# A change to a kernel

A Trainium2 kernel in Tile for eight cores. Each change is traced through the code before it is run; then its result is given, and at the end why.

## The inputs

From the reference program:

~~~python
D_MODEL = 1024
BATCH = 1
SEQ = 128
DEPTH = 2
DEC_BATCH = 1
DEC_SEQ = 256
PAST_LEN = 128
GRID_W = 64
N_MIXERS = 2
N_HYENA_LAYERS = (DEPTH + 1) // 2
N_ATTN_LAYERS = DEPTH // 2
SHORT_CONV = 3
FILTER_HIDDEN = 64
N_BANDS = 16
POS_EMB_DIM = 1 + 2 * N_BANDS
DECAY_TARGET = 1e-2
FAST_DECAY_PCT = 0.3
SLOW_DECAY_PCT = 1.5
N_HEADS = 16
HEAD_DIM = D_MODEL // N_HEADS
WIN_ROWS = 8
WIN_COLS = 16
Q_BLOCK = 128
N_GROUPS = 4
EXPERTS_PER_GROUP = 4
N_EXPERTS = N_GROUPS * EXPERTS_PER_GROUP
TOP_K = 2
D_EXPERT = 512
DEEPNORM_ALPHA = (2 * DEPTH) ** 0.25
DEEPNORM_BETA = (8 * DEPTH) ** -0.25
LN_EPS = 1e-5
kernel_name = 'hybrid_hyena_natten_hmoe_diffusion_step'
~~~

The reference program's inputs, by name, type and shape, before any split over the cores:

~~~text
x_prompt: bfloat16 [1, 128, 1024]
x_sample: bfloat16 [1, 256, 1024]
cache_k: bfloat16 [1, 1, 16, 128, 64]
cache_v: bfloat16 [1, 1, 16, 128, 64]
c: bfloat16 [1, 1024]
c_ctx: bfloat16 [1024]
w_ada: bfloat16 [2, 1024, 6144]
b_ada: bfloat16 [2, 6144]
ln_g: bfloat16 [2, 2, 1024]
ln_b: bfloat16 [2, 2, 1024]
hy_w_in: bfloat16 [1, 1024, 3072]
hy_b_in: bfloat16 [1, 3072]
hy_conv_w: bfloat16 [1, 3, 3072]
hy_conv_b: bfloat16 [1, 3072]
hy_f_w1: bfloat16 [1, 33, 64]
hy_f_b1: bfloat16 [1, 64]
hy_f_w2: bfloat16 [1, 64, 64]
hy_f_b2: bfloat16 [1, 64]
hy_f_w3: bfloat16 [1, 64, 2048]
hy_f_freq: bfloat16 [1, 64]
hy_decay: bfloat16 [1, 2048]
hy_d: bfloat16 [1, 1024]
hy_w_out: bfloat16 [1, 1024, 1024]
hy_b_out: bfloat16 [1, 1024]
na_w_qkv: bfloat16 [1, 1024, 3072]
na_b_qkv: bfloat16 [1, 3072]
na_rpb: bfloat16 [1, 16, 15, 31]
na_w_out: bfloat16 [1, 1024, 1024]
na_b_out: bfloat16 [1, 1024]
moe_w_group: bfloat16 [2, 1024, 4]
moe_b_group: bfloat16 [2, 4]
moe_w_expert: bfloat16 [2, 1024, 16]
moe_b_expert: bfloat16 [2, 16]
moe_w_up: bfloat16 [2, 16, 1024, 1024]
moe_w_down: bfloat16 [2, 16, 512, 1024]
~~~

## The kernel

This version passes the check below. Parts that the changes do not touch are left out, as marked.

~~~python
import math
import numpy as np
import ml_dtypes
import concourse.bass as bass
from concourse import mybir
BF = mybir.dt.bfloat16
F32 = mybir.dt.float32
I32 = mybir.dt.int32
ALU = mybir.AluOpType
ACTF = mybir.ActivationFunctionType
AX = mybir.AxisListType
E8 = ("core_a", "core_b", "hbm")
G8 = [list(range(8))]
ALPHA = math.sqrt(2.0)
EPS = 1e-5
TWO_PI = 2.0 * math.pi
MAGIC = 12582912.0
NEG = -1.0e30
def input_shard_spec():
    return {
        "moe_w_up": (None, E8, None, None),
        "moe_w_down": (None, E8, None, None),
    }
def _bf(a):
    return np.ascontiguousarray(a.astype(ml_dtypes.bfloat16))
def _dft(L):
    t = np.arange(L)[:, None]
    k = np.arange(L)[None, :]
    ang = 2.0 * math.pi * (k + 0.5) * t / (2 * L)
    return np.cos(ang), np.sin(ang)
def _consts():
    cS, sS = _dft(256)
    cP, sP = _dft(128)
# ... lines 34 to 43 left out
    ident = np.eye(128)
# ... lines 45 to 48 left out
    def feat(L):
        pos = np.arange(L, dtype=np.float64)[:, None]
        t = pos / (L - 1)
        bands = np.linspace(1e-4, 15, 16)
        ang = (2.0 * math.pi / L) * pos * bands
        return np.concatenate([t, np.cos(ang), -np.sin(ang)], -1), t
# ... lines 55 to 64 left out
def kernel(tc, ins, outs):
    nc = tc.nc
    ins = {k: v[:] for k, v in ins.items()}
    V, A, P, T, S = nc.vector, nc.scalar, nc.gpsimd, nc.tensor, nc.sync
    consts = [nc.inline_tensor(a, name=f"k{i}") for i, a in enumerate(_consts())]
    dft_d, id_d, mask_d, feat_d, cs_d = consts
    NOSYNC = mybir.DependencyInfo(mybir.DependencyClass.NoSync, mybir.DependencyReason.DATA)
    SYNC = mybir.DependencyInfo(mybir.DependencyClass.Sync, mybir.DependencyReason.DATA)
# ... lines 73 to 80 left out
    ):
        pid = S.partition_id()
        pidA = A.partition_id()
        pidP = P.partition_id()
        def own(n):
            return bass.ds(pid * n, n)
        def ownA(n):
            return bass.ds(pidA * n, n)
        def ownP(n):
            return bass.ds(pidP * n, n)
        def exchange(out, in_, stream=None, **kw):
            with tc.collective(replica_groups=G8, shared_outs=[out], sems=1, stream=stream) as cc:
                (r,) = cc.sems
                inc = cc.remote_dma_broadcast_einops(out, in_, remote_sem=r, **kw)
                cc.wait_inc(r, inc, acquire=[out])
        def ps(shape, dt=F32, pool=None, nm="ps"):
            pool = pool or PC
            return pool.tile(shape, dt, name=nm, tag="x")
        ident_t = W.tile([128, 128], BF, name="ident")
        ident = ident_t[:]
        prA = B.tile([18, 128], BF, name="prA")
        prF = B.tile([4, 128], BF, name="prF")
        V.memset(prF[:], 0.0)
        R_ADA = 16
        wadaA = [W.tile([128, 8, 256], BF, name=f"wadaA{l}", tag="wadaA") for l in range(2)]
        wadaB = [W.tile([128, 8, 512], BF, name=f"wadaB{l}", tag="wadaB") for l in range(2)]
        wsrc = [ins["w_ada"][l].rearrange("(t p) n -> p t n", p=128) for l in range(2)]
        featT = B.tile([33, 384], F32, name="featT", tag="mr")
        fw1 = B.tile([33, 64], BF, name="fw1")
        fw2 = B.tile([64, 64], BF, name="fw2")
        fw3 = B.tile([64, 2, 128], BF, name="fw3")
        csm = B.tile([128, 4], F32, name="csm")
        drow = B.tile([1, 128], BF, name="drow")
        decb = B.tile([128, 2, 128], BF, name="decb")
        x3 = B.tile([128, 3, 1024], BF, name="x3", tag="yrS")
        prZ = B.tile([15, 128], BF, name="prZ")
        prB = B.tile([128, 128], BF, name="prB")
        rp = B.tile([14, 128], BF, name="rp")
        ones = B.tile([128, 128], BF, name="ones")
        onesm = B.tile([128, 128], BF, name="onesm")
        S.dma_start(out=prA[0:8], in_=ins["c"][0].rearrange("(t p) -> t p", p=128))
        A.dma_start(out=ident_t[:], in_=id_d[:])
        S.dma_start(out=prA[8:16], in_=ins["c_ctx"].rearrange("(t p) -> t p", p=128))
        A.dma_start(out=prA[16:18], in_=ins["b_ada"][0][ownA(256)].rearrange("(j p) -> j p", p=128))
        for h in range(2):
            S.dma_start(out=wadaA[0][:, 4 * h : 4 * h + 4], in_=wsrc[0][:, 4 * h : 4 * h + 4, own(256)])
        A.preload_act_table_set("silu_and_others")
        S.dma_start(out=featT[:], in_=feat_d[:])
        A.dma_start(out=prF[0:1, 0:64], in_=ins["hy_f_b1"])
        S.dma_start(out=fw1[:], in_=ins["hy_f_w1"][0])
        A.dma_start(out=prF[1:2, 0:64], in_=ins["hy_f_b2"])
        A.dma_start(out=prF[2:3, 0:64], in_=ins["hy_f_freq"])
        A.dma_start(
            out=decb[:],
            in_=ins["hy_decay"][0].rearrange("(a n) -> a n", a=2)[:, ownA(128)][None].to_broadcast([128, 2, 128]),
        )
        V.memset(prB[:], 0.0)
        V.memset(rp[:], 0.0)
        V.memset(ones[:], 1.0)
        V.memset(onesm[:], 1.0 / 1024)
        chain = []
        def load(out, in_, depth=3):
            i = S.dma_start(out=out, in_=in_)
            if len(chain) >= depth:
                tc.add_manual_dep(i.ins, chain[-depth].ins.name, SYNC, reason="pace")
            chain.append(i)
            return i
        def small(out, in_):
            return S.dma_start(out=out, in_=in_)
        def big(out, in_, parts, depth=3):
            n = out.shape[1] // parts
            for i in range(parts):
                load(out[:, n * i : n * i + n], in_[:, n * i : n * i + n], depth=depth)
        R_BIN, R_CW, R_CB = 0, 3, 12
        P.dma_start(out=prZ[0:3], in_=ins["hy_b_in"][0].rearrange("(a n) -> a n", a=3)[:, ownP(128)])
        P.dma_start(out=prZ[3:12], in_=ins["hy_conv_w"][0].rearrange("j (a n) -> (j a) n", a=3)[:, ownP(128)])
        P.dma_start(out=prZ[12:15], in_=ins["hy_conv_b"][0].rearrange("(a n) -> a n", a=3)[:, ownP(128)])
        P.dma_start(out=fw2[:], in_=ins["hy_f_w2"][0])
        P.dma_start(out=csm[:], in_=cs_d[:])
        P.dma_start(out=fw3[:], in_=ins["hy_f_w3"][0].rearrange("k (a n) -> k a n", a=2)[:, :, ownP(128)])
        P.dma_start(out=drow[:], in_=ins["hy_d"][:, ownP(128)])
        R_LNG, R_LNB, R_HBO, R_NBO, R_QKV, R_AB0, R_AB1 = 0, 32, 64, 72, 80, 83, 87
        P.dma_start(out=prB[0:32], in_=ins["ln_g"].rearrange("l s (t p) -> (l s t) p", p=128))
        P.dma_start(out=prB[32:64], in_=ins["ln_b"].rearrange("l s (t p) -> (l s t) p", p=128))
        P.dma_start(out=prB[64:72], in_=ins["hy_b_out"][0].rearrange("(t p) -> t p", p=128))
        P.dma_start(out=prB[72:80], in_=ins["na_b_out"][0].rearrange("(t p) -> t p", p=128))
        P.dma_start(out=prB[80:83], in_=ins["na_b_qkv"][0].rearrange("(a n) -> a n", a=3)[:, ownP(128)])
        P.dma_start(out=prB[83:87], in_=ins["b_ada"][0, 2048:6144][ownP(512)].rearrange("(j p) -> j p", p=128))
        P.dma_start(out=prB[87:89], in_=ins["b_ada"][1, 0:2048][ownP(256)].rearrange("(j p) -> j p", p=128))
        P.dma_start(out=prB[89:93], in_=ins["b_ada"][1, 2048:6144][ownP(512)].rearrange("(j p) -> j p", p=128))
        win = W.tile([128, 8, 3, 128], BF, name="win", tag="win")
        def load_win(a):
            load(
                win[:, :, a],
                ins["hy_w_in"][0].rearrange("(t p) (a n) -> p t a n", p=128, a=3)[:, :, a, own(128)],
            )
        load(x3[:, 2], ins["x_prompt"][0])
        load_win(2)
        load(x3[:, 0:2], ins["x_sample"][0].rearrange("(t p) d -> p t d", p=128))
        load_win(1)
        load_win(0)
        big(wadaB[0], wsrc[0][:, :, 2048:6144][:, :, own(512)], 2)
        dft = W.tile([128, 2560], BF, name="dft", tag="dft")
        load(dft[:], dft_d[:])
        F_S = dft[:, 0:1024].rearrange("p (i t k) -> p i t k", i=2, t=2)
        I_S = dft[:, 1024:2048].rearrange("p (i t k) -> p i t k", i=2, t=2)
        F_P = dft[:, 2048:2304].rearrange("p (i k) -> p i k", i=2)
        I_P = dft[:, 2304:2560].rearrange("p (i k) -> p i k", i=2)
        xo = [B.tile([32, 1024], BF, name="xoS", tag="yfS"), B.tile([16, 1024], BF, name="xoP", tag="yfP")]
        small(xo[0][:], ins["x_sample"][0][own(32)])
        small(xo[1][:], ins["x_prompt"][0][own(16)])
        for h in range(2):
            small(
# ... lines 194 to 196 left out
        wr = [B.tile([128, 8, 20], BF, name=f"wr{l}") for l in range(2)]
        br = [B.tile([1, 20], BF, name=f"br{l}") for l in range(2)]
        def load_router(l):
            small(wr[l][:, :, 0:4], ins["moe_w_group"][l].rearrange("(t p) n -> p t n", p=128))
            small(wr[l][:, :, 4:20], ins["moe_w_expert"][l].rearrange("(t p) n -> p t n", p=128))
            small(br[l][:, 0:4], ins["moe_b_group"][l : l + 1])
            small(br[l][:, 4:20], ins["moe_b_expert"][l : l + 1])
        wout = [W.tile([128, 8, 1024], BF, name=f"wout{l}", tag="wout") for l in range(2)]
        big(wout[0], ins["hy_w_out"][0].rearrange("(t p) n -> p t n", p=128), 4)
        load_router(0)
        wup = [W.tile([128, 2, 8, 1024], BF, name=f"wup{l}", tag=f"wup{l}") for l in range(2)]
        wdn = [W.tile([128, 2, 4, 1024], BF, name=f"wdn{l}", tag="wdn") for l in range(2)]
        def load_up(l, e):
            big(wup[l][:, e], ins["moe_w_up"][l, e].rearrange("(t p) n -> p t n", p=128), 8)
        def load_dn(l):
            for e in range(2):
                big(wdn[l][:, e], ins["moe_w_down"][l, e].rearrange("(t p) n -> p t n", p=128), 4)
        load_up(0, 0)
        rpd = nc.dram_tensor("rpd", [14, 64 * 127], BF)
        load(rpd[:].rearrange("a (c n) -> a c n", n=127), rp[:, None, 0:127].to_broadcast([14, 64, 127]))
        load_up(0, 1)
        load_dn(0)
        big(wadaA[1], wsrc[1][:, :, own(256)], 2)
        big(wadaB[1], wsrc[1][:, :, 2048:6144][:, :, own(512)], 4)
        wqkv = W.tile([128, 8, 3, 128], BF, name="wqkv", tag="win")
        for a in (1, 0, 2):
            load(
                wqkv[:, :, a],
                ins["na_w_qkv"][0].rearrange("(t p) (a n) -> p t a n", p=128, a=3)[:, :, a, own(128)],
            )
        kc = B.tile([128, 2, 64], BF, name="kc")
        small(kc[:], ins["cache_k"][0, 0][own(2)].rearrange("h t d -> t h d"))
        vc = B.tile([128, 2, 64], BF, name="vc")
        small(vc[:], ins["cache_v"][0, 0][own(2)].rearrange("h t d -> t h d"))
        maskt = B.tile([128, 256], BF, name="maskt")
        small(maskt[:], mask_d[:])
        load_router(1)
        bias = B.tile([128, 2, 2, 256], BF, name="bias")
# ... lines 235 to 244 left out
        ST = []
        class Stream:
            pass
        for i, (nm, n, x_t) in enumerate((("S", 32, (0, 1)), ("P", 16, (2,)))):
# ... lines 249 to 252 left out
        sS, sP = ST
        order = (sP, sS)
        mods = [B.tile([128, 2, 6, 8], F32, name=f"mods{l}") for l in range(2)]
        scond = B.tile([128, 2, 8], BF, name="scond")
        pa_ = B.tile([128, 18], F32, name="pa_")
        pfc = B.tile([64, 4], F32, name="pfc")
        pzc = B.tile([128, 15], F32, name="pzc")
        pcb = B.tile([128, 96], F32, name="pcb")
        sc0 = B.tile([128, 2, 8], F32, name="sc0")
        dg = B.tile([128, 9, 128], BF, name="dg")
        zp = {}
        for s in order:
            for a in range(3):
                z = B.tile([128, s.N + 2], BF, name=f"zp{s.nm}{a}", tag=f"qk{s.nm}{a}")
# ... lines 267 to 269 left out
        def ada(l, parts):
            J = sum((2, 4)[q] for q in parts)
            pm = ps([128, J, 2], nm="pm")
            j0 = 0
            for q in parts:
                w = (wadaA, wadaB)[q][l]
                for j in range((2, 4)[q]):
                    for k in range(8):
                        T.matmul(pm[:, j0 + j], w[:, k, 128 * j : 128 * j + 128], scond[:, :, k], start=(k == 0), stop=(k == 7))
                j0 += (2, 4)[q]
            mm = B.tile([128, 2, J], F32, name=f"mm{l}{J}")
            b = pcb[:, R_AB1 : R_AB1 + 6] if l else (pcb[:, R_AB0 : R_AB0 + 4] if parts[0] else pa_[:, R_ADA : R_ADA + 2])
            V.tensor_tensor(mm[:], pm[:].rearrange("p j c -> p c j"), b[:, None, :].to_broadcast([128, 2, J]), ALU.add)
            mt = B.tile([128, 8, 2, J], F32, name=f"mt{l}{J}")
            exchange(mt[:].rearrange("p r c j -> p r (c j)"), mm[:].rearrange("p c j -> p (c j)"), repeat="R p f -> S p R f", stream="m")
            def spread(eng):
                j0 = 0
                for q in parts:
                    n_ = (2, 4)[q]
                    eng.tensor_copy(
                        mods[l][:, :, 2 * q : 2 * q + n_].rearrange("p c a b -> p c (a b)").rearrange("p c (r j) -> p c r j", j=n_),
                        mt[:, :, :, j0 : j0 + n_].rearrange("p r c j -> p c r j"),
                    )
                    j0 += n_
            return spread
        def lncol(base, l, s_):
            o = base + (l * 2 + s_) * 8
            return pcb[:, o : o + 8]
        def c2(col):
            return col[:, None, :].to_broadcast([128, 2, 8])
        def ln_mod(name, gcol, bcol, scale, shift):
            g2 = B.tile([128, 2, 8], BF, name=f"g2{name}")
            b2 = B.tile([128, 2, 8], BF, name=f"b2{name}")
            t = B.tile([128, 2, 8], F32, name=f"t2{name}")
            u_ = B.tile([128, 2, 8], F32, name=f"u2{name}")
            P.tensor_scalar_add(t[:], scale, 1.0)
            P.tensor_tensor(g2[:], t[:], c2(gcol), ALU.mult)
            P.tensor_tensor(u_[:], t[:], c2(bcol), ALU.mult)
            P.tensor_tensor(b2[:], u_[:], shift, ALU.add)
            return g2, b2
        def alpha_cols(name, l, s_):
            a = B.tile([128, 2, 8], F32, name=f"al{name}")
            P.tensor_scalar_mul(a[:, 0], lncol(R_LNG, l, s_), ALPHA)
            P.tensor_scalar_mul(a[:, 1], lncol(R_LNB, l, s_), ALPHA)
            return a[:, 0], a[:, 1]
        def mod(l, c):
            return mods[l][:, :, c]
        def bc(col, n):
            return col[:, :, None].to_broadcast([128, 8, n])
        hs = B.tile([128, 3, 128], BF, name="hs")
        hd = B.tile([128, 3, 128], BF, name="hd")
        K1 = B.tile([128, 3, 2, 128], BF, name="K1")
        K2 = B.tile([128, 3, 2, 128], BF, name="K2")
        h1 = B.tile([64, 384], F32, name="h1")
        h2 = B.tile([64, 384], BF, name="h2")
        dec = {}
        def x_transposed(s):
            s.px = []
            for half in range(2):
                px = ps([128, 4, s.N], BF, nm="px", pool=PM if s is sP else (PFS, PFP)[half])
                for k in range(4):
                    for t, tt in enumerate(s.xt):
                        c = 128 * (4 * half + k)
                        T.transpose(px[:, k, 128 * t : 128 * t + 128], x3[:, tt, c : c + 128], ident)
                s.px.append(px)
        fsc = B.tile([64, 1], F32, name="fsc")
        def sin_layer(pre, brow_, out, i):
            arg = B.tile([64, 384], F32, name=f"arg{i}", tag="yrP")
            V.tensor_scalar(arg[:], pre, pfc[:, brow_ : brow_ + 1], fsc[:], ALU.add, ALU.mult)
            m = B.tile([64, 384], F32, name=f"mr{i}", tag="mr")
            V.tensor_scalar(m[:], arg[:], MAGIC, None, ALU.add)
            V.scalar_tensor_tensor(arg[:], m[:], -MAGIC, arg[:], ALU.add, ALU.subtract)
            A.activation(out=out, in_=arg[:], func=ACTF.Sin, scale=-6.283185)
        def filter_taps(t):
            p3 = ps([128, 256], nm="p3")
            T.matmul(p3[:], h2[:, 128 * t : 128 * t + 128], fw3[:].rearrange("k a n -> k (a n)"), start=True, stop=True)
            hh = Q.tile([128, 256], F32, name="hh")
            V.tensor_tensor(hh[:], p3[:], dec[t][:], ALU.mult)
            if t != 1:
                V.tensor_tensor(hh[0:1, 0:128], hh[0:1, 0:128], drow[:], ALU.add)
            V.tensor_tensor(hs[:, t], hh[:, 0:128], hh[:, 128:256], ALU.add)
            V.tensor_tensor(hd[:, t], hh[:, 128:256], hh[:, 0:128], ALU.subtract)
        def filter_spectrum(f):
            pk = ps([128, 2, 128], nm="pk")
            for i, src in enumerate((hs, hd)):
                if f < 2:
                    for t in range(2):
                        T.matmul(pk[:, i], F_S[:, i, t, 128 * f : 128 * f + 128], src[:, t], start=(t == 0), stop=(t == 1))
                else:
                    T.matmul(pk[:, i], F_P[:, i], src[:, 2], start=True, stop=True)
            sc = 1.0 / 256 if f < 2 else 1.0 / 128
            A.mul(out=K1[:, f], in_=pk[:], mul=sc)
            A.mul(out=K2[:, f, 0], in_=pk[:, 1], mul=-sc)
            A.mul(out=K2[:, f, 1], in_=pk[:, 0], mul=sc)
        cf, ag = [None, None], [None, None]
        cq, lc = [None, None], []
        aq = [None, None]
        bgq_t = B.tile([128, 2, 8], F32, name="bgq")
        bgq = bgq_t[:]
        kcT = B.tile([128, 128], BF, name="kcT")
        def prologue():
            ppA = ps([128, 18], BF, nm="ppA")
            T.transpose(ppA[:], prA[:], ident[0:18, 0:18])
            V.tensor_copy(pa_[:], ppA[:])
            sct = B.tile([128, 16], F32, name="sct")
            A.activation(out=sct[:], in_=pa_[:, 0:16], func=ACTF.Tanh, scale=0.5)
            V.tensor_scalar(sct[:], sct[:], 0.5, 0.5, ALU.mult, ALU.add)
            V.tensor_tensor(scond[:].rearrange("p c t -> p (c t)"), sct[:], pa_[:, 0:16], ALU.mult)
            spreadA = ada(0, (0,))
            ppF = ps([64, 4], BF, nm="ppF")
            T.transpose(ppF[:], prF[:, 0:64], ident[0:4, 0:4])
            ppZ = ps([128, 16], BF, nm="ppZ")
            T.transpose(ppZ[:, 0:15], prZ[:], ident[0:15, 0:15])
            fw1f = B.tile([33, 64], F32, name="fw1f")
            V.tensor_copy(fw1f[:], fw1[:])
            p1 = ps([64, 384], nm="p1")
            T.matmul(p1[:], fw1f[:], featT[:], start=True, stop=True)
            V.tensor_copy(pfc[:], ppF[:])
            V.tensor_scalar_mul(fsc[:], pfc[:, 2:3], 1.0 / TWO_PI)
            V.tensor_copy(pzc[:], ppZ[:, 0:15])
            for a in (2, 1, 0):
                for j in range(3):
                    i = 3 * j + a
                    P.tensor_scalar_mul(dg[:, i], ident, pzc[:, R_CW + i : R_CW + i + 1])
            sin_layer(p1[:], 0, h1[:], 0)
            fw2f = B.tile([64, 64], F32, name="fw2f")
            V.tensor_copy(fw2f[:], fw2[:])
            p2 = ps([64, 384], nm="p2")
            T.matmul(p2[:], fw2f[:], h1[:], start=True, stop=True)
            x_transposed(sP)
            x_transposed(sS)
            spreadA(V)
            V.tensor_scalar_add(sc0[:], mod(0, 1), 1.0)
            modulate_x(sP)
            sin_layer(p2[:], 1, h2[:], 1)
            modulate_x(sS)
            dabs = B.tile([128, 256], F32, name="dabs")
            dfl = decb[:].rearrange("p a n -> p (a n)")
            V.scalar_tensor_tensor(dabs[:], dfl, -1.0, dfl, ALU.mult, ALU.max)
            A.preload_act_table_set("exp_and_others")
            for t in (2, 0, 1):
                d = B.tile([128, 256], F32, name=f"dec{t}", tag="vbS" if t == 0 else f"dec{t}")
                A.activation(out=d[:], in_=dabs[:], func=ACTF.Exp, scale=csm[:, t : t + 1])
                if t != 1:
                    P.tensor_scalar_mul(d[:, 128:256], d[:, 128:256], csm[:, 3:4])
                dec[t] = d
        def prologue2():
            ppB = ps([128, 128], BF, nm="ppB")
            T.transpose(ppB[:], prB[:], ident)
            V.tensor_copy(pcb[:], ppB[:, 0:96])
            ada(0, (1,))(P)
            cf[0] = ln_mod("f0", lncol(R_LNG, 0, 0), lncol(R_LNB, 0, 0), mod(0, 4), mod(0, 3))
            ag[0] = alpha_cols("f0", 0, 0)
            ag[1] = alpha_cols("f1", 1, 0)
            aq[:] = alpha_cols("q", 0, 1)
        def modulate_x(s):
            s.xm = B.tile([128, 8, s.N], BF, name=f"xm{s.nm}", tag=f"hid{s.nm}")
            for k in range(4):
                sc, sh = sc0[:, s.i, k : k + 1], mods[0][:, s.i, 0, k : k + 1]
                V.tensor_scalar(s.xm[:, k], s.px[0][:, k], sc, sh, ALU.mult, ALU.add)
                sc, sh = sc0[:, s.i, 4 + k : 5 + k], mods[0][:, s.i, 0, 4 + k : 5 + k]
                A.activation(out=s.xm[:, 4 + k], in_=s.px[1][:, k], func=ACTF.Identity, scale=sc, bias=sh)
        def first_residual(s):
            n = s.n
            xoT = B.tile([128, 8, n], F32, name=f"xoT{s.nm}", tag="dec1" if s is sS else "dec2")
            pxo = ps([128, 8, n], BF, nm="pxo")
            for k in range(8):
                T.transpose(pxo[:, k], xo[s.i][:, 128 * k : 128 * k + 128], ident[0:n, 0:n])
            A.mul(out=xoT[:], in_=pxo[:], mul=ALPHA)
            gb = B.tile([128, 8], F32, name=f"gb{s.nm}")
            P.tensor_tensor(gb[:], mods[0][:, s.i, 2], pcb[:, R_HBO : R_HBO + 8], ALU.mult)
            s.Rr = B.tile([128, 8, n], BF, name=f"Rr0{s.nm}", tag=f"Rr{s.nm}")
            P.tensor_tensor(s.Rr[:], xoT[:], bc(gb[:], n), ALU.add)
        def hyena(s):
            N, i = s.N, s.i
            nt = N // 128
            fs = (0, 1) if s is sS else (2,)
            def zmm(a):
                pz = ps([128, N], pool=PM, nm="pz")
                for k in range(8):
                    T.matmul(pz[:], win[:, k, a], s.xm[:, k], start=(k == 0), stop=(k == 7))
                bcol = pzc[:, R_BIN + a : R_BIN + a + 1]
                if s is sP:
                    V.tensor_scalar(zp[s.nm, a][:, 1 : N + 1], pz[:], bcol, None, ALU.add)
                else:
                    A.activation(out=zp[s.nm, a][:, 1 : N + 1], in_=pz[:], func=ACTF.Identity, bias=bcol)
            def conv(a):
                pcv = ps([128, N], pool=PM, nm="pcv")
                for j in range(3):
                    T.matmul(pcv[:], dg[:, 3 * j + a], zp[s.nm, a][:, j : j + N], start=(j == 0), stop=(j == 2))
                return pcv, pzc[:, R_CB + a : R_CB + a + 1]
            zmm(2)
            if s is sP:
                filter_taps(2)
            yield (1.7 if s is sS else 1.4), 0.0, False
            zmm(1)
            pcv, cb = conv(2)
            vs = B.tile([128, N], F32, name=f"vs{s.nm}", tag=f"cb{s.nm}")
            A.activation(out=vs[:], in_=pcv[:], func=ACTF.Identity, bias=cb)
            if s is sP:
                filter_spectrum(2)
                filter_taps(0)
                filter_taps(1)
            yield (1.4 if s is sS else 0.8), 0.0, False
            zmm(0)
            pcv, cb = conv(1)
            u = B.tile([128, N], BF, name=f"u{s.nm}")
            V.scalar_tensor_tensor(u[:], pcv[:], cb, vs[:], ALU.add, ALU.mult)
            if s is sP:
                filter_spectrum(0)
                filter_spectrum(1)
                prologue2()
            yield (1.4 if s is sS else 1.4), 0.4, False
            pu = ps([128, nt, 128], BF, nm="pu")
            for t in range(nt):
                T.transpose(pu[:, t], u[:, 128 * t : 128 * t + 128], ident)
            ut = B.tile([128, nt, 128], BF, name=f"ut{s.nm}")
            V.tensor_copy(ut[:], pu[:])
            pcv, cb = conv(0)
            x0s = B.tile([128, N], F32, name=f"x0{s.nm}", tag=f"cd{s.nm}")
            A.activation(out=x0s[:], in_=pcv[:], func=ACTF.Identity, bias=cb)
            yield 0.5, 0.2, False
            AB = B.tile([128, len(fs), 2, 2, 128], BF, name=f"AB{s.nm}")
            for fi, f in enumerate(fs):
                pU = ps([128, 2, 128], nm="pU")
                for i_ in range(2):
                    for t in range(nt):
                        Fm = F_S[:, i_, t, 128 * f : 128 * f + 128] if s is sS else F_P[:, i_]
                        T.matmul(pU[:, i_], Fm, ut[:, t], start=(t == 0), stop=(t == nt - 1))
                V.tensor_tensor(AB[:, fi, 0], pU[:], K1[:, f], ALU.mult)
                V.tensor_tensor(AB[:, fi, 1], pU[:], K2[:, f], ALU.mult)
            yield 0.4, 0.7, False
            py = ps([128, N], pool=s.pf, nm="py")
            cnt, tot = 0, 4 * len(fs)
            for fi in range(len(fs)):
                for i_ in range(2):
                    for h in range(2):
                        Im = I_S[:, i_, fi] if s is sS else I_P[:, i_]
                        T.matmul(py[:], AB[:, fi, i_, h], Im, start=(cnt == 0), stop=(cnt == tot - 1))
                        cnt += 1
            yx = B.tile([128, 8, s.n], BF, name=f"yx{s.nm}")
            V.tensor_tensor(yx[:].rearrange("p r i -> p (r i)"), py[:], x0s[:], ALU.mult)
            s.mix_in = yx
            yield (1.0 if s is sS else 0.4), 0.3, False
        def layer_norm(s, po, gcol, Rr, g, b, pe):
            n = s.n
            big_ = s is sS
            bn = lambda ap: ap[:, None, :].to_broadcast([128, 8, n])
            def t(shape, dt, nm):
                return B.tile(shape, dt, name=nm, tag=f"{nm}{s.nm}")
# ... lines 520 to 530 left out
            y, w, rstd = t([128, n], F32, "y0"), t([128, n], F32, "w0"), t([128, n], BF, "rstd")
            A.copy(out=mean[:], in_=pst[:, 0:n])
            A.activation(out=msq[:], in_=pst[:, 0:n], func=ACTF.Square)
            V.tensor_tensor(v1[:], vb[:, :, 0:n], bn(mean), ALU.subtract)
            V.scalar_tensor_tensor(var[:], pst[:, n : 2 * n], EPS, msq[:], ALU.add, ALU.subtract)
# ... lines 536 to 549 left out
        def residual(s, g, b):
            n = s.n
            P.tensor_tensor(s.nn[:], s.v1[:], s.bn(s.rstd), ALU.mult)
            Rr = B.tile([128, 8, n], BF, name="Rr", tag=f"Rr{s.nm}")
            tmp = B.tile([128, 8, n], BF, name="Rt", tag=f"Rt{s.nm}")
            P.tensor_tensor(tmp[:], s.nn[:], bc(g, n), ALU.mult)
            P.tensor_tensor(Rr[:], tmp[:], bc(b, n), ALU.add)
            s.Rr = Rr
        def gather(s):
            n = s.n
            hT = B.tile([128, 8, 8 * n], BF, name="hT", tag=f"hT{s.nm}")
            exchange(hT[:], s.h[:].rearrange("p k i -> p (k i)"), repeat="R p f -> S p R f", stream=("h", s.nm))
            s.hT = hT[:].rearrange("p r (k i) -> p r k i", k=8)
        def mixer_out(s, l):
            n, i = s.n, s.i
            yT = B.tile([128, 8, n], BF, name=f"yT{l}{s.nm}")
            exchange(yT[:], s.mix_in[:], rearrange="R p S f -> S p R f", stream=("y", s.nm))
            if l == 0:
                first_residual(s)
            yield (0.4 if l == 0 else 0.0), 1.5, False
            po = ps([128, 8, n], pool=s.pf, nm="po")
            for m in range(8):
                for k in range(8):
                    T.matmul(po[:, m], wout[l][:, k, 128 * m : 128 * m + 128], yT[:, k], start=(k == 0), stop=(k == 7))
            yield from layer_norm(s, po, mods[l][:, i, 2], s.Rr, cf[l][0][:, i], cf[l][1][:, i], 1.7)
            gather(s)
            yield 0.3, (2.6 if s is sS else 2.2), False
            yield from router(s, l)
        def router(s, l):
            n, h = s.n, s.h
            L = ps([n, 20], nm="L")
            for k in range(8):
                T.matmul(L[:], h[:, k], wr[l][:, k], start=(k == 0), stop=False)
            T.matmul(L[:], ones[0:1, 0:n], br[l][:], start=False, stop=True)
            def sm(shape, nm):
                return B.tile(shape, F32, name=nm, tag=f"{nm}{s.nm}")
# ... lines 586 to 591 left out
            L = lg
            V.tensor_reduce(t[:, 0:1], L[:, 0:4], op=ALU.max, axis=AX.X, negate=True)
            A.activation(out=eg[:], in_=L[:, 0:4], func=ACTF.Exp, bias=t[:, 0:1], accum_out=t[:, 1:2])
            V.tensor_scalar(ng[:], L[:, 0:4], t[:, 0:1], 0.0, ALU.add, ALU.is_lt)
            V.scalar_tensor_tensor(
                em[:], ng[:, :, None].to_broadcast([n, 4, 4]), -1e30, L[:, 4:20].rearrange("p (g j) -> p g j", g=4), ALU.mult, ALU.add
            )
            V.max(t8[:], fe)
            V.tensor_scalar_mul(t[:, 2:3], t8[:, 0:1], -1.0)
            A.activation(out=ee[:], in_=fe, func=ACTF.Exp, bias=t[:, 2:3])
            V.scalar_tensor_tensor(ee[:], fe, t8[:, 1:2], ee[:], ALU.is_ge, ALU.mult)
            V.reduce_sum(t[:, 3:4], ee[:], axis=AX.X)
# ... lines 604 to 612 left out
        def comb_rows(s):
            n = s.n
            cd = B.tile([n, 2, 8, n], BF, name="cd", tag=f"cd{s.nm}")
            for e in range(2):
                P.tensor_tensor(cd[:, e], ident[0:n, None, 0:n].to_broadcast([n, 8, n]), s.cw[:, :, e : e + 1].to_broadcast([n, 8, n]), ALU.mult)
            pcbb = ps([128, 2, s.N], nm="pcbb")
            for e in range(2):
                T.matmul(pcbb[:, e], ones[0:n, :], cd[:, e].rearrange("p r i -> p (r i)"), start=True, stop=True)
            s.cb = B.tile([128, 2, s.N], BF, name="cb", tag=f"cb{s.nm}")
            A.copy(out=s.cb[:], in_=pcbb[:])
        def moe(s, l, hook=None):
            N, n = s.N, s.n
            J = 1 if s is sS else 2
            hid = B.tile([128, 2, 4, N], BF, name="hid", tag=f"hid{s.nm}")
            fl = lambda ap: ap.rearrange("p j n -> p (j n)")
            late = []
            def scale(e, j0):
                for j in range(j0, j0 + J):
                    V.tensor_tensor(hid[:, e, j], hid[:, e, j], s.cb[:, e], ALU.mult)
            def gate(e, j0, pab):
                th = Q.tile([128, J, N], F32, name="th", tag="th")
                A.activation(out=th[:], in_=pab[:, 0], func=ACTF.Tanh, scale=0.5)
                sg = Q.tile([128, J, N], BF, name="sg", tag="sg")
                V.scalar_tensor_tensor(fl(sg[:]), fl(th[:]), 1.0, fl(pab[:, 0]), ALU.add, ALU.mult)
                V.tensor_tensor(fl(hid[:, e, j0 : j0 + J]), fl(sg[:]), fl(pab[:, 1]), ALU.mult)
                if have:
                    scale(e, j0)
                else:
                    late.append((e, j0))
            c_ = 0
            have = False
            prev = None
            for e in range(2):
                for j0 in range(0, 4, J):
# ... lines 647 to 654 left out
                    prev = (e, j0, pab)
                    yield 2.15, 0.0, True
                    c_ += 1
                    if c_ == 3:
                        comb_rows(s)
                        have = True
                        for a in late:
                            scale(*a)
                        yield 0.4, 0.0, True
                    if hook and c_ == hook[0]:
                        hook[1]()
                        yield 1.4, 0.0, True
            gate(*prev)
            pieces = 2 if s is sS else 1
            F = 8 // pieces
            G = 512 // N
            fT = ps([128, 8, n], pool=s.pf, nm="fT")
            ysa = B.tile([128, pieces, 8, F, n], BF, name="ys", tag=f"ys{s.nm}")
            yra = B.tile([128, pieces, 8, F * n], BF, name="yr", tag=f"yr{s.nm}")
            def evict(q, f0, pd):
                o = ysa[:, q, :, f0 : f0 + G].rearrange("p r f i -> p f r i")
                src = pd[:].rearrange("p f (r i) -> p f r i", r=8)
                if (f0 // G) % 2:
                    A.copy(out=o, in_=src)
                else:
                    V.tensor_copy(o, src)
                if f0 + G == F:
                    exchange(yra[:, q], ysa[:, q].rearrange("p r f i -> p r (f i)"), rearrange="R p S f -> S p R f", stream=("z", s.nm, q))
            prev = None
            for q in range(pieces):
                for f0 in range(0, F, G):
                    if prev:
                        yield 2.15, 0.0, True
                    pd = ps([128, G, N], pool=PM, nm="pd")
                    for g in range(G):
                        c = 128 * (F * q + f0 + g)
                        for e in range(2):
                            for j in range(4):
                                T.matmul(pd[:, g], wdn[l][:, e, j, c : c + 128], hid[:, e, j], start=(e + j == 0), stop=(e == 1 and j == 3))
                    if prev:
                        evict(*prev)
                    prev = (q, f0, pd)
            evict(*prev)
            yield 2.15, 2.6, True
            for q in range(pieces):
                for r in range(8):
                    T.matmul(fT[:, F * q : F * q + F].rearrange("p a b -> p (a b)"), ident, yra[:, q, r], start=(r == 0), stop=(r == 7))
            s.fT = fT
        def attention(s):
            N, n, i = s.N, s.n, s.i
            while cq[0] is None:
                yield 0.0, 0.5, False
            yield from layer_norm(s, s.fT, mods[0][:, i, 5], s.Rr, cq[0][:, i], cq[1][:, i], 1.0 if s is sS else 0.5)
            gather(s)
            residual(s, aq[0], bgq[:, i])
            yield 0.3, (4.8 if s is sS else 3.8), False
            qk = [None] * 3
            for a in (1, 0, 2):
# ... lines 713 to 716 left out
                qk[a] = B.tile([128, N], BF, name="qk", tag=f"qk{s.nm}{a}")
                if a == 0:
                    V.tensor_scalar(qk[a][:], pq[:], b, 0.125, ALU.add, ALU.mult)
                else:
                    A.activation(out=qk[a][:], in_=pq[:], func=ACTF.Identity, bias=b)
            yield (3.3 if s is sS else 1.8), 0.3, False
            units = [(h, q) for q in range(N // 128) for h in range(2)]
            w = 384 if s is sS else 128
            nk = w // 128
            po = ps([128, N], pool=s.pf, nm="pao")
            U = [dict() for _ in units]
            def score(u):
# ... lines 729 to 738 left out
                st = B.tile([128, 4], F32, name="ast", tag=f"ast{s.nm}{u}")
                V.tensor_reduce(st[:, 1:2], sp[:], op=ALU.max, axis=AX.X, negate=True)
                pr = Q.tile([128, w], BF, name=f"apr{w}")
                A.activation(out=pr[:], in_=sp[:], func=ACTF.Exp, bias=st[:, 1:2], accum_out=st[:, 2:3])
                U[u].update(st=st, pr=pr)
            def probs(u):
# ... lines 745 to 747 left out
                dgn = Q.tile([128, 128], BF, name=f"dgn{s.nm}")
# ... lines 749 to 752 left out
                pts = Q.tile([128, nk, 128], BF, name=f"pts{w}")
                if h:
                    V.tensor_copy(pts[:], pt[:])
                else:
                    A.copy(out=pts[:], in_=pt[:])
                U[u]["pts"] = pts
            def mix(u):
                h, q = units[u]
                hs_, qs = slice(64 * h, 64 * h + 64), slice(128 * q, 128 * q + 128)
                for c in range(nk):
                    vt = vv[:, c, hs_] if (c < 2 and s is sS) else (vc[:, h] if s is sS else vv[:, 0, hs_])
                    T.matmul(po[hs_, qs], vt, U[u]["pts"][:, c], start=(c == 0), stop=(c == nk - 1))
            score(0)
            score(1)
            srcs = [qk[2][:, 0:128], qk[2][:, 128:256]] if s is sS else [qk[2][:], qk[1][:]]
            vv = B.tile([128, 2, 128], BF, name=f"vv{s.nm}")
            pv = ps([128, 2, 128], BF, nm="pv")
            for t in range(2):
                T.transpose(pv[:, t], srcs[t], ident)
            A.copy(out=vv[:], in_=pv[:])
            s.vv = vv
            yield 1.0, 1.2, False
# ... lines 775 to 781 left out
            ao = B.tile([128, 8, n], BF, name=f"ao{s.nm}")
# ... lines 783 to 785 left out
        def kv_out():
            kvA = W.tile([128, 8, 256], BF, name="kvA", tag="dft")
            exchange(kvA[:], sP.vv[:].rearrange("p a n -> p (a n)"), repeat="R p f -> S p R f", stream="m")
            kvv = kvA[:].rearrange("p r (a h d) -> p r a h d", a=2, h=2)
            for i in range(2):
                for hh in range(2):
                    S.dma_start(out=outs[3 - i][0, 0].rearrange("(r h) t d -> t r h d", h=2)[:, :, hh], in_=kvv[:, :, i, hh])
        yg = W.tile([32, 2, 8, 1024], BF, name="yg", tag="wup0")
        def final(s):
            n = s.n
            yield from layer_norm(s, s.fT, mods[1][:, s.i, 5], s.Rr, lncol(R_LNG, 1, 1), lncol(R_LNB, 1, 1), 1.0 if s is sS else 0.5)
            yield 0.3, (2.8 if s is sS else 2.2), False
            yf = B.tile([n, 1024], BF, name=f"yf{s.nm}", tag=f"yf{s.nm}")
            for half in range(2):
                pf = ps([n, 512], BF, nm="pf")
                for k in range(4):
                    T.transpose(pf[:, 128 * k : 128 * k + 128], s.h[:, 4 * half + k], ident)
                if half:
                    V.tensor_copy(yf[:, 512:1024], pf[:])
                else:
                    A.copy(out=yf[:, 0:512], in_=pf[:])
            yga = yg[0:n, s.i]
            exchange(yga, yf[:], repeat="R p f -> S p R f", stream=("c", s.nm))
            S.dma_start(out=outs[1 - s.i][0].rearrange("(r i) d -> i r d", r=8), in_=yga)
            yield 1.0, 0.0, False
        def layer1_cols():
            ada(1, (0, 1))(P)
            lc.extend(
                [
                    ln_mod("f1", lncol(R_LNG, 1, 0), lncol(R_LNB, 1, 0), mod(1, 4), mod(1, 3)),
                    ln_mod("q", lncol(R_LNG, 0, 1), lncol(R_LNB, 0, 1), mod(1, 1), mod(1, 0)),
                ]
            )
            P.tensor_tensor(bgq_t[:], mod(1, 2), c2(pcb[:, R_NBO : R_NBO + 8]), ALU.mult)
            P.tensor_tensor(bgq_t[:], bgq_t[:], c2(aq[1]), ALU.add)
            cf[1], cq[:] = lc[0], lc[1]
            pkc = ps([128, 128], BF, nm="pkc")
            T.transpose(pkc[:], kc[:].rearrange("p h d -> p (h d)"), ident)
            A.copy(out=kcT[:], in_=pkc[:])
        def stream(s):
            first = s is sP
            yield from hyena(s)
            yield from mixer_out(s, 0)
            yield from moe(s, 0, None if first else (1, layer1_cols))
            yield from attention(s)
            yield from mixer_out(s, 1)
            yield from moe(s, 1, (2, kv_out) if first else None)
            yield from final(s)
        def weave(gens):
            now = 0.0
            st = [[0.0, False, g] for g in gens]
            while st:
                ready = [x for x in st if x[0] <= now + 1e-9]
                if not ready:
                    now = min(x[0] for x in st)
                    continue
                ready.sort(key=lambda x: x[1])
                x = ready[0]
                try:
                    pe, lat, bulk = next(x[2])
                except StopIteration:
                    st.remove(x)
                    continue
                now += pe
                x[0], x[1] = now + lat, bulk
        ET = mybir.EngineType
        with tc.manual_schedule(engines={ET.PE, ET.DVE, ET.Activation}):
            prologue()
            weave([stream(sP), stream(sS)])
~~~

## The check

Each version is built for the chip and then run in the instruction-level simulator with its race detector on. The run must end, and the outputs must be finite and agree with the reference within bounds. A version can fail by a data race, a semaphore race, a deadlock, NaN or inf, wrong values, a read of memory that it has not written, or a refusal by the build. The simulator fills memory that was never written with NaN and refuses most reads of bytes that still belong to an earlier tile. Tile gives a tile its slot at its first write; tiles of one tag take their slots in the order in which the code first writes them, while other ready work may be reordered; a deadlock over slots is found when the kernel is built. The race detector takes semaphore waits and drains, with what follows from them, as order. Queue order serves between TensorE's matmuls and transposes, except in the row-tile case below; on another engine it does not order a compute instruction's write after an earlier compute instruction's read, whatever the distance. It also counts as data races, when nothing orders them, two engines on one PSUM bank and 32-partition quadrant, reads included; two matmuls from different row tiles of one tiling mode into one bank and quadrant; and two Pool instructions in which different Q7 cores both read or both write the same 16 partitions, the cores being counted from each operand's start partition. A wait on an engine's compute instruction covers its earlier compute instructions. Most reads of SBUF or PSUM bytes last written under another tensor's name are refused, padding included.

## Change 1, to the kernel above

~~~diff
--- before.py
+++ after.py
@@ -124,16 +124,16 @@
         A.dma_start(out=prA[16:18], in_=ins["b_ada"][0][ownA(256)].rearrange("(j p) -> j p", p=128))
         for h in range(2):
             S.dma_start(out=wadaA[0][:, 4 * h : 4 * h + 4], in_=wsrc[0][:, 4 * h : 4 * h + 4, own(256)])
-        A.preload_act_table_set("silu_and_others")
+        A.dma_start(
+            out=decb[:],
+            in_=ins["hy_decay"][0].rearrange("(a n) -> a n", a=2)[:, ownA(128)][None].to_broadcast([128, 2, 128]),
+        )
+        A.preload_act_table_set("exp_and_others")
         S.dma_start(out=featT[:], in_=feat_d[:])
         A.dma_start(out=prF[0:1, 0:64], in_=ins["hy_f_b1"])
         S.dma_start(out=fw1[:], in_=ins["hy_f_w1"][0])
         A.dma_start(out=prF[1:2, 0:64], in_=ins["hy_f_b2"])
         A.dma_start(out=prF[2:3, 0:64], in_=ins["hy_f_freq"])
-        A.dma_start(
-            out=decb[:],
-            in_=ins["hy_decay"][0].rearrange("(a n) -> a n", a=2)[:, ownA(128)][None].to_broadcast([128, 2, 128]),
-        )
         V.memset(prB[:], 0.0)
         V.memset(rp[:], 0.0)
         V.memset(ones[:], 1.0)
@@ -152,22 +152,14 @@
             for i in range(parts):
                 load(out[:, n * i : n * i + n], in_[:, n * i : n * i + n], depth=depth)
         R_BIN, R_CW, R_CB = 0, 3, 12
+        P.dma_start(out=csm[:], in_=cs_d[:])
         P.dma_start(out=prZ[0:3], in_=ins["hy_b_in"][0].rearrange("(a n) -> a n", a=3)[:, ownP(128)])
         P.dma_start(out=prZ[3:12], in_=ins["hy_conv_w"][0].rearrange("j (a n) -> (j a) n", a=3)[:, ownP(128)])
         P.dma_start(out=prZ[12:15], in_=ins["hy_conv_b"][0].rearrange("(a n) -> a n", a=3)[:, ownP(128)])
         P.dma_start(out=fw2[:], in_=ins["hy_f_w2"][0])
-        P.dma_start(out=csm[:], in_=cs_d[:])
         P.dma_start(out=fw3[:], in_=ins["hy_f_w3"][0].rearrange("k (a n) -> k a n", a=2)[:, :, ownP(128)])
         P.dma_start(out=drow[:], in_=ins["hy_d"][:, ownP(128)])
         R_LNG, R_LNB, R_HBO, R_NBO, R_QKV, R_AB0, R_AB1 = 0, 32, 64, 72, 80, 83, 87
-        P.dma_start(out=prB[0:32], in_=ins["ln_g"].rearrange("l s (t p) -> (l s t) p", p=128))
-        P.dma_start(out=prB[32:64], in_=ins["ln_b"].rearrange("l s (t p) -> (l s t) p", p=128))
-        P.dma_start(out=prB[64:72], in_=ins["hy_b_out"][0].rearrange("(t p) -> t p", p=128))
-        P.dma_start(out=prB[72:80], in_=ins["na_b_out"][0].rearrange("(t p) -> t p", p=128))
-        P.dma_start(out=prB[80:83], in_=ins["na_b_qkv"][0].rearrange("(a n) -> a n", a=3)[:, ownP(128)])
-        P.dma_start(out=prB[83:87], in_=ins["b_ada"][0, 2048:6144][ownP(512)].rearrange("(j p) -> j p", p=128))
-        P.dma_start(out=prB[87:89], in_=ins["b_ada"][1, 0:2048][ownP(256)].rearrange("(j p) -> j p", p=128))
-        P.dma_start(out=prB[89:93], in_=ins["b_ada"][1, 2048:6144][ownP(512)].rearrange("(j p) -> j p", p=128))
         win = W.tile([128, 8, 3, 128], BF, name="win", tag="win")
         def load_win(a):
             load(
@@ -179,6 +171,14 @@
         load(x3[:, 0:2], ins["x_sample"][0].rearrange("(t p) d -> p t d", p=128))
         load_win(1)
         load_win(0)
+        S.dma_start(out=prB[0:32], in_=ins["ln_g"].rearrange("l s (t p) -> (l s t) p", p=128))
+        S.dma_start(out=prB[32:64], in_=ins["ln_b"].rearrange("l s (t p) -> (l s t) p", p=128))
+        S.dma_start(out=prB[64:72], in_=ins["hy_b_out"][0].rearrange("(t p) -> t p", p=128))
+        S.dma_start(out=prB[72:80], in_=ins["na_b_out"][0].rearrange("(t p) -> t p", p=128))
+        S.dma_start(out=prB[80:83], in_=ins["na_b_qkv"][0].rearrange("(a n) -> a n", a=3)[:, own(128)])
+        S.dma_start(out=prB[83:87], in_=ins["b_ada"][0, 2048:6144][own(512)].rearrange("(j p) -> j p", p=128))
+        S.dma_start(out=prB[87:89], in_=ins["b_ada"][1, 0:2048][own(256)].rearrange("(j p) -> j p", p=128))
+        S.dma_start(out=prB[89:93], in_=ins["b_ada"][1, 2048:6144][own(512)].rearrange("(j p) -> j p", p=128))
         big(wadaB[0], wsrc[0][:, :, 2048:6144][:, :, own(512)], 2)
         dft = W.tile([128, 2560], BF, name="dft", tag="dft")
         load(dft[:], dft_d[:])
@@ -364,6 +364,7 @@
         cf, ag = [None, None], [None, None]
         cq, lc = [None, None], []
         aq = [None, None]
+        late = []
         bgq_t = B.tile([128, 2, 8], F32, name="bgq")
         bgq = bgq_t[:]
         kcT = B.tile([128, 128], BF, name="kcT")
@@ -387,6 +388,16 @@
             V.tensor_copy(pfc[:], ppF[:])
             V.tensor_scalar_mul(fsc[:], pfc[:, 2:3], 1.0 / TWO_PI)
             V.tensor_copy(pzc[:], ppZ[:, 0:15])
+            dabs = B.tile([128, 256], F32, name="dabs")
+            dfl = decb[:].rearrange("p a n -> p (a n)")
+            V.scalar_tensor_tensor(dabs[:], dfl, -1.0, dfl, ALU.mult, ALU.max)
+            for t in (2, 0, 1):
+                d = B.tile([128, 256], F32, name=f"dec{t}", tag="vbS" if t == 0 else f"dec{t}")
+                A.activation(out=d[:], in_=dabs[:], func=ACTF.Exp, scale=csm[:, t : t + 1])
+                if t != 1:
+                    P.tensor_scalar_mul(d[:, 128:256], d[:, 128:256], csm[:, 3:4])
+                dec[t] = d
+            A.preload_act_table_set("silu_and_others")
             for a in (2, 1, 0):
                 for j in range(3):
                     i = 3 * j + a
@@ -394,30 +405,22 @@
             sin_layer(p1[:], 0, h1[:], 0)
             fw2f = B.tile([64, 64], F32, name="fw2f")
             V.tensor_copy(fw2f[:], fw2[:])
+            x_transposed(sP)
             p2 = ps([64, 384], nm="p2")
             T.matmul(p2[:], fw2f[:], h1[:], start=True, stop=True)
-            x_transposed(sP)
             x_transposed(sS)
             spreadA(V)
             V.tensor_scalar_add(sc0[:], mod(0, 1), 1.0)
             modulate_x(sP)
             sin_layer(p2[:], 1, h2[:], 1)
             modulate_x(sS)
-            dabs = B.tile([128, 256], F32, name="dabs")
-            dfl = decb[:].rearrange("p a n -> p (a n)")
-            V.scalar_tensor_tensor(dabs[:], dfl, -1.0, dfl, ALU.mult, ALU.max)
-            A.preload_act_table_set("exp_and_others")
-            for t in (2, 0, 1):
-                d = B.tile([128, 256], F32, name=f"dec{t}", tag="vbS" if t == 0 else f"dec{t}")
-                A.activation(out=d[:], in_=dabs[:], func=ACTF.Exp, scale=csm[:, t : t + 1])
-                if t != 1:
-                    P.tensor_scalar_mul(d[:, 128:256], d[:, 128:256], csm[:, 3:4])
-                dec[t] = d
         def prologue2():
             ppB = ps([128, 128], BF, nm="ppB")
             T.transpose(ppB[:], prB[:], ident)
             V.tensor_copy(pcb[:], ppB[:, 0:96])
-            ada(0, (1,))(P)
+            late.append(ada(0, (1,)))
+        def prologue3():
+            late[0](V)
             cf[0] = ln_mod("f0", lncol(R_LNG, 0, 0), lncol(R_LNB, 0, 0), mod(0, 4), mod(0, 3))
             ag[0] = alpha_cols("f0", 0, 0)
             ag[1] = alpha_cols("f1", 1, 0)
@@ -459,25 +462,22 @@
                     T.matmul(pcv[:], dg[:, 3 * j + a], zp[s.nm, a][:, j : j + N], start=(j == 0), stop=(j == 2))
                 return pcv, pzc[:, R_CB + a : R_CB + a + 1]
             zmm(2)
-            if s is sP:
-                filter_taps(2)
             yield (1.7 if s is sS else 1.4), 0.0, False
             zmm(1)
             pcv, cb = conv(2)
             vs = B.tile([128, N], F32, name=f"vs{s.nm}", tag=f"cb{s.nm}")
             A.activation(out=vs[:], in_=pcv[:], func=ACTF.Identity, bias=cb)
             if s is sP:
-                filter_spectrum(2)
-                filter_taps(0)
-                filter_taps(1)
+                filter_taps(2)
             yield (1.4 if s is sS else 0.8), 0.0, False
             zmm(0)
             pcv, cb = conv(1)
             u = B.tile([128, N], BF, name=f"u{s.nm}")
             V.scalar_tensor_tensor(u[:], pcv[:], cb, vs[:], ALU.add, ALU.mult)
             if s is sP:
-                filter_spectrum(0)
-                filter_spectrum(1)
+                filter_spectrum(2)
+                filter_taps(0)
+                filter_taps(1)
                 prologue2()
             yield (1.4 if s is sS else 1.4), 0.4, False
             pu = ps([128, nt, 128], BF, nm="pu")
@@ -498,6 +498,12 @@
                         T.matmul(pU[:, i_], Fm, ut[:, t], start=(t == 0), stop=(t == nt - 1))
                 V.tensor_tensor(AB[:, fi, 0], pU[:], K1[:, f], ALU.mult)
                 V.tensor_tensor(AB[:, fi, 1], pU[:], K2[:, f], ALU.mult)
+            if s is sP:
+                filter_spectrum(0)
+                filter_spectrum(1)
+            else:
+                A.preload_act_table_set("exp_and_others")
+                prologue3()
             yield 0.4, 0.7, False
             py = ps([128, N], pool=s.pf, nm="py")
             cnt, tot = 0, 4 * len(fs)
@@ -661,9 +667,8 @@
                         for a in late:
                             scale(*a)
                         yield 0.4, 0.0, True
-                    if hook and c_ == hook[0]:
-                        hook[1]()
-                        yield 1.4, 0.0, True
+                    if hook and c_ in hook:
+                        yield hook[c_](), 0.0, True
             gate(*prev)
             pieces = 2 if s is sS else 1
             F = 8 // pieces
@@ -809,7 +814,12 @@
             S.dma_start(out=outs[1 - s.i][0].rearrange("(r i) d -> i r d", r=8), in_=yga)
             yield 1.0, 0.0, False
         def layer1_cols():
-            ada(1, (0, 1))(P)
+            late.append(ada(1, (0, 1)))
+            pkc = ps([128, 128], BF, nm="pkc")
+            T.transpose(pkc[:], kc[:].rearrange("p h d -> p (h d)"), ident)
+            A.copy(out=kcT[:], in_=pkc[:])
+        def layer1_cols2():
+            late[1](V)
             lc.extend(
                 [
                     ln_mod("f1", lncol(R_LNG, 1, 0), lncol(R_LNB, 1, 0), mod(1, 4), mod(1, 3)),
@@ -819,17 +829,14 @@
             P.tensor_tensor(bgq_t[:], mod(1, 2), c2(pcb[:, R_NBO : R_NBO + 8]), ALU.mult)
             P.tensor_tensor(bgq_t[:], bgq_t[:], c2(aq[1]), ALU.add)
             cf[1], cq[:] = lc[0], lc[1]
-            pkc = ps([128, 128], BF, nm="pkc")
-            T.transpose(pkc[:], kc[:].rearrange("p h d -> p (h d)"), ident)
-            A.copy(out=kcT[:], in_=pkc[:])
         def stream(s):
             first = s is sP
             yield from hyena(s)
             yield from mixer_out(s, 0)
-            yield from moe(s, 0, None if first else (1, layer1_cols))
+            yield from moe(s, 0, None if first else {1: lambda: layer1_cols() or 1.4, 4: lambda: layer1_cols2() or 0.0})
             yield from attention(s)
             yield from mixer_out(s, 1)
-            yield from moe(s, 1, (2, kv_out) if first else None)
+            yield from moe(s, 1, {2: lambda: kv_out() or 0.0} if first else None)
             yield from final(s)
         def weave(gens):
             now = 0.0
~~~

### Trace

1. Hunks in the diff's order.
   - Prologue DMAs: `decb` moves earlier on the Activation queue; the first preload names `exp_and_others`.
   - Pool DMAs: `csm` becomes first; the eight `prB` loads leave Pool.
   - Sync DMAs: the same eight `prB` loads appear after `load_win(0)`, with `own` in place of `ownP`.
   - A kernel-level list `late = []` is added.
   - `prologue`: `dabs`, the three `dec` tiles (tags `dec2`, `vbS`, `dec1`) and their Pool scalings move before the sin layers; `p2` is taken after `x_transposed(sP)`.
   - `prologue2` keeps `pcb` and the `ada(0, (1,))` matmuls and exchange, but stores the returned spread; the new `prologue3` calls `late[0](V)` and then builds `cf[0]`, `ag`, `aq`.
   - `hyena`: filter taps and spectra move one or more segments later for P; `prologue3()` is called from S's fifth segment.
   - `moe`: `hook` becomes a dict from count to a callable that gives the cost.
   - `layer1_cols` is split into two parts, run at counts 1 and 4 of S; `kv_out` stays at count 2 of P.

2. The DMA moves. `prB` rows 0 to 92 are loaded by eight DMAs after `V.memset(prB[:], 0.0)`, which stands earlier in the code, so the overlap becomes a traced dependency. `own(n)` uses `pid` from the Sync engine, and the DMAs are issued from Sync, so register and queue agree. Slices keep their sizes: 32+32+8+8+3+4+2+4 = 93 rows. `decb` uses `ownA` on the Activation queue. None of these casts, and all keep their dtypes, which matches the Trainium skill's page on DMA, where plain copies may go by SP or ACT. Closed.

3. Is `dec` overwritten before its late use? `dec[0]` has tag `vbS`, and `dec1` and `dec2` are shared with `xoT` of S and P. `filter_taps(2)` is now in P's second segment, and `filter_taps(0)` and `(1)` in its third. `xoTP` is first written in P's `mixer_out`, and `xoTS` later in S's. The reads are emitted first, so `xoT` waits for them. `dec` reads `csm`, whose DMA is emitted earlier. Closed by `filter_taps(0)` standing before P's third yield.

4. `p2` after `x_transposed(sP)`: `px` of P comes from `PM`, while `p2` comes from the default `PC`. `p2` needs `h1`, whose Activation instruction from `sin_layer(p1[:], 0, h1[:], 0)` is emitted earlier. The order of `PC` tiles stays ppA, pm, ppF, ppZ, p1, p2. No new circular wait appears here.

5. The order in which the two streams are emitted must be found, since work now crosses from S to P and back. `weave([stream(sP), stream(sS)])` lists P first; the sort on `x[1]` is stable, so P goes first whenever it is ready and neither is bulk. By hand:
   - P1 costs 1.4: now 1.4, P ready 1.4.
   - P2 costs 0.8: now 2.2, P ready 2.2.
   - P3 costs 1.4, latency 0.4: now 3.6, P ready 4.0. `prologue2` is here.
   - S1 costs 1.7: now 5.3, S ready 5.3.
   - P4 costs 0.5, latency 0.2: now 5.8, P ready 6.0.
   - S2 costs 1.4: now 7.2, S ready 7.2.
   - P5 costs 0.4, latency 0.7: now 7.6, P ready 8.3. `filter_spectrum(0)` and `(1)` are here.
   - S3 costs 1.4, latency 0.4: now 9.0, S ready 9.4.
   - P6 costs 0.4, latency 0.3: now 9.4, P ready 9.7.
   - S4 costs 0.5, latency 0.2: now 9.9, S ready 10.1.
   - At 9.9 only P is ready (9.7). P leaves `hyena` and runs the first part of `mixer_out(sP, 0)`, cost 0.4, latency 1.5: now 10.3, P ready 11.8.
   - S5 runs next, with `prologue3()`.

6. Does S read `K1[:, 0]` and `K1[:, 1]` before they are written? They are written in P5 at 7.2, and S5 starts at 10.3. Closed by P5 preceding S5 in the list. P itself reads only `K1[:, 2]`, written in P3 and read in P5.

7. Is `late[0]` present when `prologue3` runs? `late.append(ada(0, (1,)))` is in P3, at 2.2. Present. `moe` has its own local `late`, which hides nothing that its hooks use, since `layer1_cols` and `layer1_cols2` close over the kernel-level list. `layer1_cols` appends index 1, and `late[1]` is called at count 4 after count 1. Closed.

8. Is `cf[0]` set when P evaluates `cf[l][0][:, i]`? That expression stands after `mixer_out`'s first yield, so at 11.8 or later, and S5 has run at 10.3. Set by then. P's attention still waits on `while cq[0] is None`.

9. Who writes what `mixer_out(sP, 0)` reads in its first part? For `l == 0` it calls `first_residual(s)`, which emits `P.tensor_tensor(gb[:], mods[0][:, s.i, 2], pcb[:, R_HBO : R_HBO + 8], ALU.mult)`. `pcb` was written in P3. For `mods[0]` index 2, the spread writes `mods[l][:, :, 2 * q : 2 * q + n_]`: q = 0 writes indices 0 and 1 (`spreadA(V)` in the prologue), and q = 1 writes 2 to 5. The q = 1 spread is now only `late[0](V)` in `prologue3`, emitted in S5.

10. Could the call order of step 5 be wrong at that point? The close tie is S4 at 9.4: both sides are the same sum (now after S3, plus 0.4), and P is not ready until 9.7, so S4 comes first in any case. S5 cannot be taken before 10.1, and P's `mixer_out` is taken at 9.9. The same order holds on all eight cores, since the costs are Python constants.

11. What follows from a read emitted before its write? Tile tracks dependencies from the order of tracing, so the DVE spread of S5 becomes a write after the Pool read, and waits for it; no dependency makes the Pool read wait for the spread. Pool may be reordered, yet only within those dependencies. The read of `mods[0][:, 1, 2]`, 8 fp32 per partition, always precedes the only write to those bytes. The tile was given its slot at `spreadA(V)`, but this part of it is unwritten, and the simulator has NaN there. `gb` then feeds `s.Rr` and P's layer norm.

12. Before the change the spread was `ada(0, (1,))(P)` inside `prologue2`, at P3, so it preceded `first_residual(sP)`. S's own `first_residual` is emitted after S5 and S6 and reads written bytes. Only P's is affected.

13. Remaining places. The `exp_and_others` preload in S5 only selects an activation table. `hook[c_]()` gives 1.4 or 0.0 through `or`, since the functions return None. Parts of `moe` and `layer_norm` are left out, but no line of theirs can write `mods` before P's `mixer_out` begins, as neither has been entered yet.

14. Weighing: the unwritten read of `mods[0][:, 1, 2]` is certain on every schedule, and no refusal, race or circular wait was found ahead of it. The forecast is a read of never-written memory; its visible trace may be NaN, but the cause is the read.

Verdict before the run: it reads memory that it has not written, or goes out of bounds (chance of passing: 4 in 100).

### Result

The version read memory that it had not written, or went out of bounds.

~~~text
concourse.bass_interp.WorkerFailure: Worker process crashed during simulation: 1 (exit code 1), 2 (exit code 1), 3 (exit code 1), 4 (exit code 1), 5 (exit code 1), 6 (exit code 1), 7 (exit code 1), 8 (exit code 1)
Worker 1 raised RuntimeError: Attempt to read data for sbuf tensor mods0_294 (id: 45) accessed memory that's uninitialized
(The other workers' errors are in this exception's `raised`, and on stderr.)
~~~

## Trying a fix

Steps 9 and 11 found this fault. Worker 1 names `mods0_294`, the tile `mods[0]`: `first_residual(sP)` reads its index 2 before `late[0](V)` in S's fifth segment writes it. A repair must trace that spread first; calling `prologue3()` directly before P's `first_residual` keeps it late and on DVE.

~~~diff
--- before.py
+++ after.py
@@ -504,5 +504,4 @@
             else:
                 A.preload_act_table_set("exp_and_others")
-                prologue3()
             yield 0.4, 0.7, False
             py = ps([128, N], pool=s.pf, nm="py")
@@ -572,4 +571,6 @@
             exchange(yT[:], s.mix_in[:], rearrange="R p S f -> S p R f", stream=("y", s.nm))
             if l == 0:
+                if s is sP:
+                    prologue3()
                 first_residual(s)
             yield (0.4 if l == 0 else 0.0), 1.5, False
~~~

The spread now precedes the `gb` read in the trace, so Tile makes Pool wait for DVE. Its inputs `pcb` and `mt` come from `prologue2`, two or more segments earlier, and S reads these columns later. No tile or PSUM request is added. DVE waits for the `mt` exchange before S5's products, but that exchange needs nothing from S5 on any core. The remaining risk is a second fault, hidden so far, in the layer-1 split or in left-out lines. Chance of passing: 85 in 100.

The patched version passed the check.

The patched version passed: the uninitialized read is gone, and no second fault showed in the layer-1 split. It was not run on a chip. The patch cures the fault. It gives up one segment of the deferral: the DVE spread, with its wait for `mt`, now precedes S's fifth-segment products. The end of P's sixth `hyena` segment would also come before the read, but no run tested that place.

## Why change 1 failed

The rule comes from the trace's account of Tile and from the code: dependencies follow the order of tracing, so a read traced first gets no wait on a later write; the later write waits for the read. Before the change `ada(0, (1,))(P)` in P's third segment traced the write first, which protected the `gb` line.

A chip would be harmed: Pool would multiply by whatever those bytes held, and the result enters P's residual `s.Rr` (not run).

The trace in hindsight. Steps 5, 9, 10 and 11 decided it and hold; the times of step 5 recount correctly.

Step 4 rested on `PC` order without the pool's left-out buffer count; the patched version keeps that order and passed, which settles that doubt for the check.

To carry over. When a change defers a write into a callback run by another generator of a hand-ordered interleave, compute the trace order from the yielded costs and check that every read of each slice, in both streams, is traced after it.
